# A change to a kernel

A Trainium2 kernel in raw Bass. Each change is traced through the code before it is run; then its result is given, and at the end why.

## The inputs

From the reference program:

~~~python
D_MODEL = 1024
BATCH = 1
SEQ = 1024
DEPTH = 2
GRID_W = 64
CTX_LEN = 256
N_MIXERS = 3
N_MOD = 6
EPS = 1e-6
F32 = jnp.float32
GLA_HEADS = 4
GLA_DK = D_MODEL // 2
GLA_DV = D_MODEL
GLA_HK = GLA_DK // GLA_HEADS
GLA_HV = GLA_DV // GLA_HEADS
GLA_GATE_RANK = 16
GLA_TAU = 16.0
GLA_CHUNK = 64
GLA_IN = 2 * GLA_DK + 2 * GLA_DV
MLA_HEADS = 8
MLA_NOPE = 128
MLA_ROPE = 64
MLA_QK = MLA_NOPE + MLA_ROPE
MLA_V = 128
MLA_Q_RANK = 256
MLA_KV_RANK = 128
MLA_IN = MLA_Q_RANK + MLA_KV_RANK + MLA_ROPE
MLA_QBLOCK = 128
ROPE_THETA = 10000.0
SSM_INNER = 2 * D_MODEL
SSM_HEADDIM = 64
SSM_HEADS = SSM_INNER // SSM_HEADDIM
SSM_STATE = 128
SSM_GROUPS = 4
SSM_CONV = 3
SSM_CHUNK = 64
SSM_BC = SSM_GROUPS * SSM_STATE
SSM_XBC = SSM_INNER + 2 * SSM_BC
SSM_IN = SSM_INNER + SSM_XBC + 2 * SSM_HEADS
FFN_HIDDEN = 2816
FFN_CONV = 3
N_GLA = len(range(0, DEPTH, N_MIXERS))
N_MLA = len(range(1, DEPTH, N_MIXERS))
N_SSM = len(range(2, DEPTH, N_MIXERS))
~~~

The reference program's inputs, by name, type and shape:

~~~text
x: float32 [1, 1024, 1024]
c: float32 [1, 1024]
ctx: float32 [1, 256, 1024]
c_ctx: float32 [1024]
ada_w: float32 [2, 1024, 6144]
ada_b: float32 [2, 6144]
norm_mix_w: float32 [2, 1024]
norm_ffn_w: float32 [2, 1024]
ffn_w_up: float32 [2, 1024, 5632]
ffn_conv_w: float32 [2, 3, 5632]
ffn_conv_b: float32 [2, 5632]
ffn_w_down: float32 [2, 2816, 1024]
gla_w_in: float32 [1, 1024, 3072]
gla_w_g1: float32 [1, 2, 1024, 16]
gla_w_g2: float32 [1, 2, 16, 512]
gla_b_g: float32 [1, 2, 512]
gla_norm_w: float32 [1, 256]
gla_w_out: float32 [1, 1024, 1024]
mla_w_in: float32 [1, 1024, 448]
mla_q_a_norm: float32 [1, 256]
mla_w_uq: float32 [1, 256, 1536]
mla_kv_a_norm: float32 [1, 128]
mla_w_ukv: float32 [1, 128, 2048]
mla_q_norm: float32 [1, 192]
mla_k_norm: float32 [1, 192]
mla_w_out: float32 [1, 1024, 1024]
ssm_w_in: float32 [0, 1024, 5184]
ssm_conv_w: float32 [0, 3, 3072]
ssm_conv_b: float32 [0, 3072]
ssm_dt_bias: float32 [0, 2, 32]
ssm_a_log: float32 [0, 2, 32]
ssm_d: float32 [0, 32]
ssm_norm_w: float32 [0, 2048]
ssm_w_out: float32 [0, 2048, 1024]
~~~

## The kernel

This version passes the check below. Parts that the changes do not touch are left out, as marked.

~~~python
import itertools
from contextlib import ExitStack, contextmanager
import numpy as np
import concourse.bass as bass
from concourse import mybir
F32 = mybir.dt.float32
F32R = mybir.dt.float32r
ACT = mybir.ActivationFunctionType
ALU = mybir.AluOpType
AX = mybir.AxisListType
P = 128
D = 1024
KD = D // P
CTX, SEQ = 256, 1024
# ... lines 15 to 17 left out
BANK = 512
KB = 1024
GH, GDK, GDV = 4, 128, 256
# ... lines 21 to 37 left out
BOTH_SEQ = ((0, CTX, 1), (CTX, T, 0))
# ... lines 39 to 43 left out
class Chip:
# ... lines 45 to 48 left out
        self.psf = self.ps[:, :, :].rearrange("p b n -> p (b n)")
        self.total = self.at("squares_total", 218, [P, T])
    def at(self, name, kb, shape, dt=F32):
        self.n += 1
        return self.nc.alloc_sbuf_tensor_at(f"{name}_{self.n}", shape, dt, offset=int(kb * KB))
    def sem(self, name):
        self.n += 1
        self.stage_sems.append(self.nc.alloc_semaphore(name=f"{name}_{self.n}"))
        return self.stage_sems[-1]
# ... lines 58 to 64 left out
    def sems(self, *names):
        return [self.sem(n) for n in names]
class Modulation:
    FIRST, REST0 = 16, 32
    def __init__(self, c, adaw_d):
        self.c, self.adaw_d = c, adaw_d
        c.mod = c.at("mod", 17, [P, 96, 2])
        c.normw = c.at("normw", 17.75, [P, 4, KD])
        c.ones = c.at("ones", 18, [P, P])
        c.ident = c.at("ident", 18.5, [P, P])
        c.eps = c.at("eps", 19, [P, 1])
        c.q_scale = c.at("q_scale", 20.5, [P, 2 * GH])
        self.cond = c.at("cond", 91, [P, 2, D])
        self.bias = c.at("adab", 99, [P, 96])
# ... lines 79 to 98 stand in the diff
                act.dma_start(x[:, k, :], x_d[:, k, :]).then_inc(x_in[k], 16)
                if k == 0:
# ... lines 101 to 124 stand in the diff
        w_in = [c.sem(f"adaw_ring{s}") for s in range(slots)]
        mod_set = c.sem("mod_set")
        ends = list(itertools.accumulate(len(conds(n)) for n in blocks))
        def load(sp, tile):
            if tile == 0 and opened is not None:
                sp.wait_ge(*opened)
            for i in range(tile * len(blocks) // tiles, (tile + 1) * len(blocks) // tiles):
                if i >= slots:
                    sp.wait_ge(mod_set, ends[i - slots])
                sp.dma_start(raw[:, i % slots, :], self.adaw_d[blocks[i]]).then_inc(w_in[i % slots], 16)
        @block.vector
        def _(dve):
            done = 0
            for i, n in enumerate(blocks):
                dve.wait_ge(w_in[i % slots], 16 * (i // slots + 1))
                for j in conds(n):
                    if done:
                        dve.wait_ge(mod_set, done)
                    self.dot(dve, raw[:, i % slots, :], n, j, junk).then_inc(mod_set, 1)
# ... lines 144 to 150 stand in the diff
    wide = c.at("wide", kb, [P, 3, T])
    summing = total is None
    if summing:
        total = c.at("total", kb + 20, [P, T])
    rstd = c.at("rstd", kb + 25, [P, T])
    gain = c.at("gain", 20.75, [P, KD, 2])
    gain_set, squared, added, summed, logged, rstd_set, scaled, hi_set, low_first, lo_set = c.sems(
        "gain_set", "squared", "added", "summed", "logged", "rstd_set", "scaled", "hi_set", "low_first",
        "lo_set")
    ns = len(seqs)
    base = layer * 48 + which * 24
    groups = ALL if first == 0 else LATENT
    pad = lead(groups)
    latent_rstd = c.psf[:, 6 * BANK:6 * BANK + SEQ]
# ... lines 165 to 167 left out
    def _(act):
        act.preload_act_table_set("natural_log_exp_and_others")
        for k in range(KD if summing else 0):
            if k >= 2:
                act.wait_ge(added, k - 1)
            if x_in is not None:
                act.wait_ge(x_in[k], 16)
# ... lines 175 to 177 left out
        else:
            act.wait_ge(added, KD)
            act.wait_ge(eps_set, 3)
        act.activation(total[:, span], c.psf[:, pad:pad + n], ACT.Ln, scale=1.0 / D,
                       bias=c.eps[:, :]).then_inc(logged, 1)
        act.wait_ge(logged, 1)
        if first < CTX:
            act.activation(rstd[:, first:CTX], total[:, first:CTX], ACT.Exp, scale=-0.5).then_inc(rstd_set, 1)
        act.activation(latent_rstd, total[:, CTX:T], ACT.Exp, scale=-0.5).then_inc(rstd_set, 1)
        act.wait_ge(gain_set, 1)
        for k in range(KD):
            for q, (a, b, j) in enumerate(seqs):
                act.wait_ge(scaled, ns * k + q + 1)
                act.activation(h_hi[:, k, a:b], wide[:, k % 3, a:b], ACT.Identity,
                               bias=c.mod[:, base + k, j:j + 1]).then_inc(hi_set, 1)
    @block.vector
    def _(dve):
        nj = len(seqs)
        dve.scalar_tensor_tensor(gain[:, :, 0:nj], c.mod[:, base + 8:base + 16, 0:nj], 1.0,
                                 c.normw[:, 2 * layer + which, :].unsqueeze(2).broadcast_to([P, KD, nj]),
                                 ALU.add, ALU.mult).then_inc(gain_set, 1)
        for k in range(KD if summing and x_in is None else 0):
# ... lines 200 to 202 left out
            else:
                dve.wait_ge(added, k)
                dve.tensor_tensor(total[:, span], total[:, span], wide[:, k % 2, span],
                                  ALU.add).then_inc(added, 1)
# ... lines 207 to 214 left out
        dve.wait_ge(rstd_set, 2 if first < CTX else 1)
        dve.wait_ge(gain_set, 1)
        scale(0)
        for k in range(KD):
            if k + 1 < KD:
                scale(k + 1)
            for q, (a, b, j) in enumerate(seqs):
                dve.wait_ge(hi_set, ns * k + q + 1)
                low = dve.scalar_tensor_tensor(h_lo[:, k, a:b], wide[:, k % 3, a:b], c.mod[:, base + k, j:j + 1],
                                               h_hi[:, k, a:b].bitcast(F32), ALU.add, ALU.subtract)
                low.then_inc(lo_set if q == ns - 1 else low_first, 1)
    @block.tensor
    def _(pe):
        if x_in is not None:
            pe.wait_ge(consts_in, 48)
            for k in range(KD):
                pe.wait_ge(squared, k + 1)
                for t, m in groups:
# ... lines 233 to 238 stand in the diff
        for t, m in groups:
            mm = pe.matmul(c.psf[:, pad + t - first:pad + t - first + m], c.ones[:, :], total[:, t:t + m],
                           start=True, stop=True)
        mm.then_inc(summed, 1)
    return lo_set
def weight_tiles(c, kb, kt):
    return (c.at("w_raw", kb, [P, 2, kt, P]), c.at("w_hi", kb + kt, [P, 2, kt, P], F32R),
            c.at("w_lo", kb + 2 * kt, [P, 2, kt, P], F32R))
def place_weights(c, block, w_d, kb, kt, freed):
    raw, w_hi, w_lo = weight_tiles(c, kb, kt)
    w_in, hi_set, split = c.sems("placed_in", "placed_hi_set", "placed_split")
    @block.sync
    def _(sp):
        sp.wait_ge(*freed)
        sp.dma_start(raw[:, :, :, :], w_d[0:2].rearrange("s p k n -> p s k n")).then_inc(w_in, 16)
    @block.gpsimd
    def _(pool):
        pool.wait_ge(w_in, 16)
        for s in range(2):
            pool.tensor_scalar(w_hi[:, s, :, :], raw[:, s, :, :], 1.0, 1.0, ALU.mult, ALU.mult
                               ).then_inc(hi_set, 1)
            pool.wait_ge(hi_set, s + 1)
# ... lines 261 to 268 stand in the diff
        "w_hi_set", "w_split", "tile_done", "tile_read", "squared", "squares_added")
    copied = [c.sem(f"copied{s}") for s in range(2)]
    spilled = c.sem("spilled")
    span = slice(groups[0][0], T)
    w_in = [c.sem(f"w_in{s}") for s in range(2)]
    n, pad = sum(m for _, m in groups), lead(groups)
    @block.sync
# ... lines 276 to 283 stand in the diff
            return
        with sp.Fori(have, tiles // 2, 1) as i:
            for s in range(2):
                sp.wait_ge(split, i * 2 + s + 1)
                sp.dma_start(raw[:, s, :, :], w_d[i * 2 + s]).then_inc(w_in[s], 16)
        if beside is not None and on == "scalar":
            sp.dma_start(*beside).then_inc(copied[0], 16)
            sp.wait_ge(copied[0], 16)
    @block.gpsimd
    def _(pool):
        pool.sem_inc(split, 2 + 2 * have)
        with pool.Fori(have, tiles // 2, 1) as i:
            for s in range(2):
                pool.wait_ge(w_in[s], (i + (1 - have)) * 16)
                pool.wait_ge(done, i * 2 + s + 1)
                pool.nop(nofuse=True)
                pool.tensor_scalar(w_hi[:, s, :, :], raw[:, s, :, :], 1.0, 1.0, ALU.mult,
                                   ALU.mult).then_inc(hi_set, 1)
                pool.wait_ge(hi_set, i * 2 + (s + 1 - 2 * have))
                pool.tensor_tensor(w_lo[:, s, :, :], raw[:, s, :, :],
                                   w_hi[:, s, :, :].bitcast(F32), ALU.subtract).then_inc(split, 1)
    @block.tensor
    def _(pe):
        pe.sem_inc(done, 2)
        def product(s, k, at, t, m):
            for a, b in split_passes(w_hi, w_lo, x_hi, x_lo):
                mm = pe.matmul(c.psf[:, at:at + m], a[:, s, k, :], b[:, k, t:t + m],
                               start=(k == 0 and a is w_hi and b is x_hi), stop=(k == kt - 1 and a is w_lo))
# ... lines 312 to 317 stand in the diff
                    for t, m in groups:
                        mm = product(s, k, 3 * s * BANK + pad + t - groups[0][0], t, m)
                    if k == kt - 1:
                        mm.then_inc(done, 1)
        if tokens is not None:
            turn, finished, value = tokens
            def share(g, work):
                t, m = groups[g]
                for s, k in work:
                    mm = product(s, k, 3 * s * BANK + pad + t, t, m)
                    if g == len(groups) - 1 and k == kt - 1:
                        mm.then_inc(done, 1)
            work = [(s, k) for s in range(2) for k in range(kt)]
            for n in range(groups[0][1] // P):
                turn(pe, n)
            pe.wait_ge(split, 4)
# ... lines 334 to 343 left out
        with pe.Fori(0 if ready is None and tokens is None else 1, tiles // 2, 1) as i:
            for s in range(2):
                pe.wait_ge(split, i * 2 + s + 3)
# ... lines 347 to 351 left out
    if beside is not None and on == "vector":
        @block.scalar
        def _(act):
# ... lines 355 to 359 left out
            if squares is not None:
# ... lines 361 to 371 left out
                if spill is not None:
                    act.wait_ge(spilled, 16 * tiles)
    @engine_of(block, on)
    def _(eng):
        eng.sem_inc(read, 2)
        def tile(i, s):
# ... lines 378 to 380 left out
            evacuate(eng, i * 2 + s, c.psf[:, 3 * s * BANK + pad:3 * s * BANK + pad + n]).then_inc(read, 1)
# ... lines 382 to 385 left out
        else:
            _, sq, total = squares
            def add(m, slot):
# ... lines 389 to 406 left out
def low_rank_weights(c, block, wg1_d, kb):
    raw = c.at("wg1", kb, [P, KD, 64])
    w_hi = c.at("wg1_hi", kb + 2, [P, KD, 64], F32R)
    w_lo = c.at("wg1_lo", kb + 4, [P, KD, 64], F32R)
    w_in, hi_set, split = c.sems("wg1_in", "wg1_hi_set", "wg1_split")
    @block.scalar
    def _(act):
        act.dma_start(raw[:, :, :], wg1_d).then_inc(w_in, 16)
    @block.gpsimd
    def _(pool):
        pool.wait_ge(w_in, 16)
        pool.tensor_scalar(w_hi[:, :, :], raw[:, :, :], 1.0, 1.0, ALU.mult, ALU.mult).then_inc(hi_set, 1)
        pool.wait_ge(hi_set, 1)
        pool.tensor_tensor(w_lo[:, :, :], raw[:, :, :], w_hi[:, :, :].bitcast(F32),
                           ALU.subtract).then_inc(split, 1)
    return w_hi, w_lo, split
def gla_low_rank(c, block, weights, h_hi, h_lo, g1, psum_read):
    w_hi, w_lo, split = weights
    pad = lead(ALL)
    done, ones_set, read = c.sems("g1_done", "g1_ones", "g1_read")
    @block.gpsimd
    def _(pool):
        pool.memset(g1[:, :], 1.0).then_inc(ones_set, 1)
    @block.tensor
    def _(pe):
        pe.wait_ge(split, 1)
        pe.wait_ge(*psum_read)
        for t, m in ALL:
            for k in range(KD):
                for a, b in split_passes(w_hi, w_lo, h_hi, h_lo):
                    mm = pe.matmul(c.psf[0:64, pad + t:pad + t + m], a[:, k, :], b[:, k, t:t + m],
                                   start=(k == 0 and a is w_hi and b is h_hi),
                                   stop=(k == KD - 1 and a is w_lo))
        mm.then_inc(done, 1)
    @block.scalar
    def _(act):
        act.wait_ge(done, 1)
        act.wait_ge(ones_set, 1)
        for q in (0, 32):
            act.activation(g1[q:q + RANK, :], c.psf[q:q + RANK, pad:pad + T], ACT.Copy).then_inc(read, 1)
def first_value_weights(c, block, wvr_d, w_read, ring_read):
    W = 256
    raw = c.at("wvr_raw", 61, [P, 2, KD, W])
    w_hi = c.at("wvr_hi", 181, [P, 2, KD, W], F32R)
    w_lo = c.at("wvr_lo", 197, [P, 2, KD, W], F32R)
    w_in, hi_set, split = c.sems("wvr0_in", "wvr0_hi_set", "wvr0_split")
    @block.sync
    def _(sp):
        sp.wait_ge(*w_read)
        sp.dma_start(raw[:, 0, :, :], wvr_d[0]).then_inc(w_in, 16)
    @block.gpsimd
    def _(pool):
        pool.wait_ge(w_in, 16)
        pool.wait_ge(*ring_read)
        pool.tensor_scalar(w_hi[:, 0, :, :], raw[:, 0, :, :], 1.0, 1.0, ALU.mult, ALU.mult).then_inc(hi_set, 1)
        pool.wait_ge(hi_set, 1)
        pool.tensor_tensor(w_lo[:, 0, :, :], raw[:, 0, :, :], w_hi[:, 0, :, :].bitcast(F32),
                           ALU.subtract).then_inc(split, 1)
# ... lines 465 to 476 left out
def gla_values(c, wvr_d, vr_d, h_hi, h_lo, modulate, weights, gates, g1, w2_d, tree_d):
    nc, W, RING = c.nc, 256, 5
    tiles = 2 * D // W
    raw, w_hi, w_lo = weights
    out = c.at("vr_out", 218, [P, RING, W])
    hi_set, split, done, read, small, tree_set = c.sems("wvr_hi_set", "wvr_split", "vr_done", "vr_read", "w2_in",
                                                        "tree_set")
    w_in = [c.sem(f"wvr_in{s}") for s in range(2)]
    stored = [c.sem(f"vr_stored{q}") for q in range(RING)]
    g1_copied, gate_done, gate_read, neg_set, exp_set, log_set, lg_set, lgh_set, lg_split = c.sems(
        "g1_copied", "gate_done", "gate_read", "neg_set", "exp_set", "log_set", "lg_set", "lgh_set", "lg_split")
    tree_in = c.sem("tree_in")
# ... lines 489 to 492 left out
    with c.stage() as block:
        load_more, modulated = modulate.later(block, range(48, 96), lambda n: (0, 1) if n < 64 else (0,), 3, 77,
                                              c.psf[:, 6 * BANK:8 * BANK], tiles)
        @block.sync
        def _(sp):
            for m in range(tiles):
                if m:
                    sp.wait_ge(split, m + 1)
                    sp.dma_start(raw[:, m % 2, :, :], wvr_d[m]).then_inc(w_in[m % 2], 16)
                load_more(sp, m)
            sp.wait_ge(split, tiles + 2)
            sp.wait_ge(*modulated)
            sp.dma_start(gates.tree_raw[:, :], tree_d).then_inc(tree_in, 16)
            sp.wait_ge(done, free(tiles - 2, NT))
            sp.dma_start(gates.w2[:, :], w2_d).then_inc(small, 16)
        @block.gpsimd
        def _(pool):
            pool.sem_inc(split, 3)
            for m in range(1, tiles):
                s = m % 2
                pool.wait_ge(w_in[s], (m + 1) // 2 * 16)
                pool.wait_ge(done, m * NT + 1)
                pool.nop(nofuse=True)
                pool.tensor_scalar(w_hi[:, s, :, :], raw[:, s, :, :], 1.0, 1.0, ALU.mult,
                                   ALU.mult).then_inc(hi_set, 1)
                pool.wait_ge(hi_set, m)
                pool.tensor_tensor(w_lo[:, s, :, :], raw[:, s, :, :],
                                   w_hi[:, s, :, :].bitcast(F32), ALU.subtract).then_inc(split, 1)
            pool.wait_ge(tree_in, 16)
            pool.tensor_scalar(gates.tree[:, :, :], gates.tree_raw[:, :].rearrange("p (a b) -> p a b", a=2),
                               1.0, 1.0, ALU.mult, ALU.mult).then_inc(tree_set, 1)
        @block.tensor
        def _(pe):
            def tokens(i, s, t):
# ... lines 527 to 556 left out
        def _(act):
# ... lines 558 to 560 left out
            def tokens(i, u, function):
# ... lines 562 to 602 left out
        def _(dve):
            for d in range(2):
                dve.wait_ge(gate_read, d + 1)
                if d:
                    dve.wait_ge(lg_split, d)
                dve.scalar_tensor_tensor(gates.lg[:, :], gates.x[:, :], -1.0, gates.x[:, :], ALU.mult, ALU.min
                                         ).then_inc(neg_set, 1)
                dve.wait_ge(log_set, d + 1)
                dve.scalar_tensor_tensor(gates.lg[:, :], gates.x[:, :], 0.0, gates.lg[:, :], ALU.min,
                                         ALU.subtract).then_inc(lg_set, 1)
                dve.wait_ge(lgh_set, d + 1)
                dve.tensor_tensor(gates.lg_lo[:, d, :], gates.lg[:, :], gates.lg_hi[:, d, :].bitcast(F32),
                                  ALU.subtract).then_inc(lg_split, 1)
# ... lines 616 to 659 left out
        def _(sp):
            sp.dma_start(mask[:, :, :], mask_d).then_inc(mask_in, 16)
            for at, sem in ((slice(0, 2), v_first), (slice(2, NT), v_rest)):
                sp.dma_start(v[:, at, :], vr_d[at, :, 0:D].rearrange("t p n -> p t n")).then_inc(sem, 16)
            sp.dma_start(w2[:, :], w2_d).then_inc(w2_in, 16)
        @block.gpsimd
        def _(pool):
            def body(pool, s, chunk, nxt, prev, fresh, prev_fresh):
                for u in range(U):
                    d, h = divmod(u, GH)
                    pool.wait_ge(e_set, s * U + (u + 1))
                    pool.wait_ge(turned, s * U + (u + 1))
                    for lo, hi in zip(PARTS, PARTS[1:]):
                        pool.tensor_tensor(
                            kd[u % 2][:, lo * P:hi * P].rearrange("p (b t) -> p b t", t=P),
                            e[:, u % 2, (LEVEL + lo) * P:(LEVEL + hi) * P].rearrange("p (b t) -> p b t", t=P),
                            qk[:, GH + h, bass.ds(chunk[d] * P, P)].unsqueeze(1).broadcast_to([P, hi - lo, P]),
                            ALU.mult).then_inc(k_set, 1)
            steps(pool, body)
# ... lines 679 to 925 left out
def gla_finish(c, block, o, y_hi, y_lo, gnorm_d, vr_d):
# ... lines 927 to 930 left out
    junk = c.at("squares", 103, [P, GH, GDV])
    r = c.at("r", 151, [P, 2, D])
    y = c.at("y", 159, [P, 2, D])
    small, squared, logged, rs_set, normed, gated, turned, hi_set, lo_set = c.sems(
        "small", "squared", "logged", "rs_set", "normed", "gated", "y_turned", "y_hi_set", "y_lo_set")
    r_in = [c.sem(f"r_in{s}") for s in range(2)]
    def tiles(eng, ahead, behind):
# ... lines 938 to 947 left out
    def _(sp):
        sp.dma_start(gnorm[:, :], gnorm_d.broadcast_to([P, GDV])).then_inc(small, 16)
    @block.scalar
    def _(act):
        act.preload_act_table_set("natural_log_exp_and_others")
        act.sem_inc(squared, GH)
        def sums(i, s):
# ... lines 955 to 1014 left out
HK = KD // 2
PAIRS = FT // 2
RING = 3
# ... lines 1018 to 1029 left out
def block_ffn(c, block, layer, resid, first, seqs, wup_d, conv_d, wdn_d, blocks_d, spill_d, out_d, squares):
# ... lines 1031 to 1049 left out
    raw = c.at("up_raw", 181, [P, 2, KD, P])
    s1, s2 = c.at("w_sum1", 189, [P, HK, P]), c.at("w_sum2", 191, [P, HK, P])
    w_hi = [c.at(f"w_hi{q}", 193 + 4 * q, [P, HK, P], F32R) for q in range(RING)]
    w_lo = [c.at(f"w_lo{q}", 195 + 4 * q, [P, HK, P], F32R) for q in range(RING)]
# ... lines 1054 to 1088 left out
        at = V0 if half else G0
# ... lines 1090 to 1106 left out
    def down_steps(eng, q, body, head, after=None):
# ... lines 1108 to 1233 left out
    def _(pool):
# ... lines 1235 to 1240 left out
        def split(f, s, pos, count, source):
# ... lines 1242 to 1319 left out
    def _(pe):
        for at, m in pieces(V0, n):
# ... lines 1322 to 1379 left out
        def ready(s):
# ... lines 1381 to 1418 left out
    def _(act):
# ... lines 1420 to 1440 left out
        def centre(f, half):
            act.activation(y[:, half, :], u(half), ACT.Identity,
                           scale=cw[:, bass.ds(f * 8 + (half * 4 + 1), 1)],
                           bias=cw[:, bass.ds(f * 8 + (half * 4 + 3), 1)]).then_inc(centred, 1)
# ... lines 1445 to 1500 left out
        ready = (None, None, s3_set, None, s2_set, s1_set, s4_set)
# ... lines 1502 to 1566 left out
    def _(dve):
# ... lines 1568 to 1572 left out
        if ns > 1:
            dve.tensor_tensor(shift_ctx[:, :, :], c.mod[:, base:base + KD, 1:2], c.mod[:, base:base + KD, 0:1],
                              ALU.subtract).then_inc(gain_set, 1)
# ... lines 1576 to 1584 left out
        def low_part(pos, k, source, bias):
# ... lines 1586 to 1588 left out
            if bias is None:
                dve.tensor_tensor(x_lo[name][:, k, :], source[:, k, :], hi, ALU.subtract).then_inc(x_split, 1)
# ... lines 1591 to 1599 left out
        def first_gate(f):
            dve.wait_ge(moved, f * 3 + 1)
            dve.wait_ge(product_done, f * 7 + (2 + RING))
            dve.tensor_tensor(slot(G0), slot(G0), ua[:, :], ALU.add).then_inc(mixed, 1)
        def second_gate(f):
            dve.wait_ge(moved, f * 3 + 3)
            dve.tensor_tensor(slot(G0 + W), slot(G0 + W), ua[:, :], ALU.add).then_inc(mixed, 1)
        def second_value(f, part):
# ... lines 1608 to 1613 left out
            dve.tensor_tensor(ub[:, at:at + m], here, ub[:, at:at + m], ALU.add).then_inc(mixed, 1)
            dve.wait_ge(mixed, f * sums_n + (3 + 2 * part))
            dve.tensor_tensor(here, here, ua[:, at:at + m], ALU.add).then_inc(mixed, 1)
        def first_value(f):
            dve.wait_ge(product_done, f * 7 + (7 + RING))
            dve.wait_ge(mixed, f * sums_n + (sums_n - 1))
            dve.tensor_tensor(slot(V0), slot(V0), ub[:, :], ALU.add).then_inc(mixed, 1)
# ... lines 1621 to 1652 left out
        def taps(f, half):
            dve.wait_ge(centred, f * 2 + (half + 1))
            for a, b, _ in seqs:
                a, b = a - first, b - first
                dve.scalar_tensor_tensor(
                    y[:, half, a + 1:b], u(half)[:, a:b - 1], cw[:, bass.ds(f * 8 + half * 4, 1)],
                    y[:, half, a + 1:b], ALU.mult, ALU.add).then_inc(tap, 1)
            dve.wait_ge(tap, f * tap_n + ns * (half + 1))
            behind = cw[:, bass.ds(f * 8 + (half * 4 + 2), 1)]
            if half == 0:
                for a, b, _ in seqs:
                    a, b = a - first, b - first
                    dve.scalar_tensor_tensor(y[:, 0, a:b - 1], u(0)[:, a + 1:b], behind, y[:, 0, a:b - 1],
                                             ALU.mult, ALU.add).then_inc(gate_read, 1)
            else:
                dve.scalar_tensor_tensor(late[:, 0:n - 1], late[:, 1:n], behind, y[:, 1, 0:n - 1],
                                         ALU.mult, ALU.add).then_inc(tap, 1)
# ... lines 1670 to 1677 left out
        def join(f, parity, pair):
            dve.wait_ge(kept, f + 1)
            if parity == 0:
                dve.wait_ge(block_out[3], pair * 16 + 16)
                dve.tensor_tensor(t1[:, :], late[:, W:n], even[:, 0:W], ALU.subtract).then_inc(joined, 1)
            else:
                dve.wait_ge(block_out[2], pair * 16 + 16)
                dve.wait_ge(joined, pair * 4 + 5)
                dve.tensor_tensor(t2[:, :], late[:, W:n], t1[:, :], ALU.subtract).then_inc(joined, 1)
                dve.wait_ge(block_out[5], pair * 16 + 16)
                dve.tensor_tensor(t3[:, :], late[:, W:n], even[:, W:n], ALU.subtract).then_inc(joined, 1)
                dve.wait_ge(block_out[6], pair * 16 + 16)
                dve.wait_ge(joined, pair * 4 + 6)
                dve.tensor_tensor(t4[:, :], late[:, 0:W], t2[:, :], ALU.subtract).then_inc(joined, 1)
# ... lines 1692 to 1713 left out
        def add(q, m):
# ... lines 1715 to 1743 left out
        def total_up(q):
            col = int(TO[q][-1][1]) - 1
            for m in range(HK):
# ... lines 1747 to 1752 left out
                dve.tensor_tensor(c.total[:, at:at + W], c.total[:, at:at + W], sq[:, m, :], ALU.add
                                  ).then_inc(totalled, 1)
        for q in range(1, 7):
            down_steps(dve, q, low_step, 2, {0: adds, 1: total_up} if squares and q > 3 else {0: adds})
        adds(6)
        if squares:
            total_up(6)
def load_store(c, pairs):
    done = c.sem("copied")
    with c.stage() as block:
        @block.sync
        def _(sp):
            for dst, src in pairs:
                sp.dma_start(dst, src).then_inc(done, 16)
            sp.wait_ge(done, 16 * len(pairs))
def gla_layer(c, a, x0):
    h_hi = c.at("h0_hi", 101, [P, KD, T], F32R)
    h_lo = c.at("h0_lo", 141, [P, KD, T], F32R)
    qk = c.at("qk", 21, [P, 2 * GH, T])
    g1 = c.at("g1", 213, [64, T])
    def keep(act, m, ps):
        return act.activation(qk[:, bass.ds(m, 1), :], ps.unsqueeze(1), ACT.Copy,
# ... lines 1775 to 1787 stand in the diff
    gla_values(c, a["wvr"], a["vr"], h_hi, h_lo, modulate, weights, gates, g1, a["w2"], a["tree"])
    v = c.at("v", 71, [P, NT, D])
    o = c.at("o", 111, [P, NT, D])
    gla_scan(c, qk, v, o, g1, gates, a["mask"], a["w2"], a["vr"])
    y_hi = c.at("y_hi", 21, [P, KD, T], F32R)
    y_lo = c.at("y_lo", 61, [P, KD, T], F32R)
    resid = c.at("resid", 141, [P, KD, T])
    with c.stage() as block:
        tokens = gla_finish(c, block, o, y_hi, y_lo, a["gnorm"], a["vr"])
        add_projection(c, block, a["wgo"], y_hi, y_lo, resid, ALL, BOTH_SEQ, 0, 181, (resid[:, :, :], a["xT"]),
                       c.total, tokens=tokens, spill=a["spill0"])
    return resid
def add_projection(c, block, w_d, y_hi, y_lo, resid, groups, seqs, layer, kb, load, total, ready=None,
                   tokens=None, placed=None, spill=None):
    first = groups[0][0]
    added = c.sem("resid_added")
    sq = c.at("resid_sq", kb + 3 * KD, [P, 2, T])
    def evacuate(dve, m, ps):
        for a, b, j in seqs:
            r = resid[:, bass.ds(m, 1), a:b]
            last = dve.scalar_tensor_tensor(
                r, ps[:, a - first:b - first].unsqueeze(1),
# ... lines 1810 to 1813 left out
    project(c, block, w_d, KD, KD, y_hi, y_lo, groups, kb, evacuate, on="vector", beside=load,
            squares=(resid, sq, total), ready=ready, tokens=tokens, placed=placed, spill=spill)
def block_layer(c, a, layer, resid, first, seqs, out_d=None):
# ... lines 1817 to 1820 left out
def mla_constants(c, block, a):
# ... lines 1822 to 1824 left out
    consts_in = c.sem("consts_in")
    @block.sync
    def _(sp):
        pairs = ((qa[:, :], a["qa"]), (kva[:, :], a["kva"]), (norms[:, 0:2], a["qn"]), (norms[:, 2:4], a["kn"]),
                 (half[:, :], a["eye"][2]), (fold[:, :], a["eye"][3]), (rope[:, :], a["rope"]))
        for dst, src in pairs:
            sp.dma_start(dst, src).then_inc(consts_in, 16)
        sp.wait_ge(consts_in, 16 * len(pairs))
    return qa, kva, norms, half, fold, rope
def mla_latents(c, block, raw, cq_hi, cq_lo, ckv, ckv_hi, ckv_lo, k_pe, pe_sq, consts):
# ... lines 1835 to 1841 left out
    squared, summed, logged, rstd_set, full_set, hi_set, lo_set, rotated, folded, copied = c.sems(
# ... lines 1843 to 1847 left out
    def _(act):
        for j in range(4):
            act.activation(sq[:, j, :], raw[:, j, :], ACT.Square).then_inc(squared, 1)
        for n, (at, width) in enumerate(((A, Q_RANK), (B, P))):
            act.wait_ge(summed, n + 1)
            act.activation(total[:, n, :], c.psf[:, at:at + T], ACT.Ln, scale=1.0 / width,
                           bias=c.eps[:, :]).then_inc(logged, 1)
        for n in range(2):
            act.wait_ge(logged, n + 1)
            act.activation(rstd[:, n, :], total[:, n, :], ACT.Exp, scale=-0.5).then_inc(rstd_set, 1)
        act.wait_ge(summed, 3)
        act.activation(pe_sq[:, :], c.psf[:, A:A + T], ACT.Copy).then_inc(copied, 1)
        act.wait_ge(folded, 1)
        act.activation(k_pe[:, :], c.psf[:, B:B + T], ACT.Copy).then_inc(copied, 1)
    @block.tensor
    def _(pe):
        def total_of(at, w, tiles):
            for t, m in KEYS:
                for j in tiles:
                    mm = pe.matmul(c.psf[:, at + t:at + t + m], w[:, :], sq[:, j, t:t + m],
                                   start=(j == tiles[0]), stop=(j == tiles[-1]))
            mm.then_inc(summed, 1)
        pe.wait_ge(squared, 4)
        total_of(A, c.ones, (0, 1))
        total_of(B, c.ones, (2,))
        pe.wait_ge(logged, 1)
        total_of(A, half, (3,))
        pe.wait_ge(logged, 2)
        pe.wait_ge(rotated, 1)
        for t, m in KEYS:
            mm = pe.matmul(c.psf[:, B + t:B + t + m], fold[:, :], turn[:, t:t + m], start=True, stop=True)
        mm.then_inc(folded, 1)
    @block.vector
    def _(dve):
        dve.scalar_tensor_tensor(turn[:, :], raw[:, 3, :], norms[:, 3:4], rope[:, :], ALU.mult, ALU.mult
                                 ).then_inc(rotated, 1)
        dve.wait_ge(rstd_set, 1)
        for j in range(2):
            dve.scalar_tensor_tensor(full[:, j, lat], raw[:, j, lat], qa[:, j:j + 1], rstd[:, 0, lat],
                                     ALU.mult, ALU.mult).then_inc(full_set, 1)
        dve.wait_ge(rstd_set, 2)
        dve.scalar_tensor_tensor(ckv[:, :], raw[:, 2, :], kva[:, :], rstd[:, 1, :], ALU.mult, ALU.mult
                                 ).then_inc(full_set, 1)
        for j in range(2):
            dve.wait_ge(hi_set, j + 1)
            dve.tensor_tensor(cq_lo[:, j, :], full[:, j, lat], cq_hi[:, j, :].bitcast(F32),
                              ALU.subtract).then_inc(lo_set, 1)
        dve.wait_ge(hi_set, 3)
        dve.tensor_tensor(ckv_lo[:, :], ckv[:, :], ckv_hi[:, :].bitcast(F32), ALU.subtract
                          ).then_inc(lo_set, 1)
    def rounding(pool):
        for j in range(3):
            pool.wait_ge(full_set, j + 1)
            dst, src = (cq_hi[:, j, :], full[:, j, lat]) if j < 2 else (ckv_hi[:, :], ckv[:, :])
            pool.tensor_scalar(dst, src, 1.0, 1.0, ALU.mult, ALU.mult).then_inc(hi_set, 1)
# ... lines 1903 to 1912 left out
def attention(c, block, a, cq_hi, cq_lo, ckv, ckv_hi, ckv_lo, k_pe, pe_sq, rope, norms, o2, latents):
# ... lines 1914 to 1943 left out
    (wv_in, wk_in, wq_in, w_hi_set, w_split, consts_set, piece_done, act_read, dve_read, k_sq_set, k_logged,
     k_rstd_set, k_normed, kp_set, k_hi_set, k_lo_set, q_sq_set, q_added, q_hi_set, q_pe_hi_set, fold_in, k_lo_zero,
     q_rstd_set, v_hi_set) = c.sems(
# ... lines 1947 to 1949 left out
    (s_done, max_set, neg_set, p_set, inv_set, normed, turned, pth_set, ptl_set, pv_done, o_set) = c.sems(
# ... lines 1951 to 1968 left out
    def column(t, key):
# ... lines 1970 to 1977 left out
    def _(sp):
        def load(h, slot):
            sp.dma_start(wk[:, :], a["wukv"][h, :, 0:P]).then_inc(wk_in, 16)
            sp.dma_start(wq[:, :, :], a["wuq"][h]).then_inc(wq_in, 16)
            if begins(h):
                sp.wait_ge(*rope_read)
            else:
                sp.wait_ge(piece_done, (h - 1) * NP + number("v", 0) + 1)
            sp.dma_start(wv[:, slot, :], a["wukv"][h, :, P:2 * P]).then_inc(wv_in, 16)
        def body(h, slot, follows):
            if follows:
                sp.wait_ge(w_split, h * 2 + 2)
                load(h + 1, 1 - slot)
        load(0, 0)
        sp.wait_ge(*latents_set)
        sp.dma_start(fold[:, :], a["eye"][3]).then_inc(fold_in, 16)
        heads(sp, body)
    @block.gpsimd
    def _(pool):
        def prepare(h, step, part, slot):
# ... lines 1998 to 2037 left out
            elif step == "q_pe":
                pool.wait_ge(q_sq_set, h * 4 + SQUARES["q_pe", part])
                squares = q_sq[part]
# ... lines 2041 to 2267 left out
    def _(dve):
# ... lines 2269 to 2277 left out
        def prepare(h, step, part, slot):
# ... lines 2279 to 2306 left out
            elif step == "q_fold":
                dve.wait_ge(q_pe_hi_set, h * 2 + (part + 1))
                dve.tensor_tensor(q_hi[ROPE:P, 1, half], work[ROPE:P, :], q_hi[ROPE:P, 1, half].bitcast(F32),
                                  ALU.subtract).then_inc(dve_read, 1)
# ... lines 2311 to 2363 left out
def mla_layer(c, a, resid):
    h_hi = c.at("h1_hi", 21, [P, KD, T], F32R)
    h_lo = c.at("h1_lo", 61, [P, KD, T], F32R)
    raw = c.at("latents", 101, [P, 4, T])
    def keep(act, m, ps):
        return act.activation(raw[:, bass.ds(m, 1), :], ps.unsqueeze(1), ACT.Copy)
    with c.stage() as block:
        ready = normalise(c, block, 1, 0, resid, h_hi, h_lo, 101, 0, BOTH_SEQ, c.total)
# ... lines 2372 to 2382 left out
    with c.stage() as block:
# ... lines 2384 to 2386 left out
        placed = place_weights(c, block, a["wmo"], 181, KD, pieces)
    y_hi = c.at("y1_hi", 53, [P, KD, T], F32R)
    y_lo = c.at("y1_lo", 93, [P, KD, T], F32R)
    with c.stage() as block:
        ready = split_outputs(c, block, o2, y_hi, y_lo)
        add_projection(c, block, a["wmo"], y_hi, y_lo, resid, LATENT, LATENT_SEQ, 1, 181,
                       (resid[:, :, CTX:T], a["spill"]), c.total, ready, placed=placed, spill=a["spill1"])
def split_outputs(c, block, o2, y_hi, y_lo):
    hi_set, lo_set = c.sems("y_hi_set", "y_lo_set")
    @block.scalar
    def _(act):
        for k in range(MH):
            act.activation(y_hi[:, k, CTX:T], o2[:, k, :], ACT.Copy).then_inc(hi_set, 1)
    @block.vector
    def _(dve):
        for k in range(MH):
            dve.wait_ge(hi_set, k + 1)
            dve.tensor_tensor(y_lo[:, k, CTX:T], o2[:, k, :], y_hi[:, k, CTX:T].bitcast(F32), ALU.subtract
                              ).then_inc(lo_set, 1)
    return lo_set
def build(nc, a, out):
    with ExitStack() as ctx:
        c = Chip(nc, ctx)
        x0 = c.at("x0", 21, [P, KD, T])
# ... lines 2411 to 2434 left out
def rope_table():
    n = ROPE // 4
    inv = np.float32(10000.0) ** (-np.arange(n, dtype=np.float32) / np.float32(n))
    at = np.arange(SEQ)
    ang = np.concatenate([(at // 64)[:, None].astype(np.float32) * inv,
                          (at % 64)[:, None].astype(np.float32) * inv], axis=1)
    cos, sin = np.cos(ang).T, np.sin(ang).T
    table = np.zeros((P, T), np.float32)
    table[:ROPE, :CTX] = 1.0
    table[:ROPE, CTX:] = np.concatenate([cos, cos])
    table[ROPE:, CTX:] = np.concatenate([-sin, sin])
    return table
def tiles_of(w, width):
    k, m = w.shape
    return np.ascontiguousarray(w.reshape(k // P, P, m // width, width).transpose(2, 1, 0, 3))
def columns(v):
    return np.ascontiguousarray(v.reshape(-1, P).T)
def swapped(a):
    h = a.shape[-1] // 2
    return np.concatenate([a, a[..., h:], a[..., :h]], axis=-1)
def lay_out(i):
    i = {k: np.asarray(v) for k, v in i.items()}
    tokens = np.concatenate([i["ctx"][0], i["x"][0]])
    a = {}
# ... lines 2459 to 2464 stand in the diff
    half = np.zeros((P, P), np.float32)
    half[:ROPE] = 1.0
    fold = np.tile(np.eye(ROPE, dtype=np.float32), (2, 2))
    a["eye"] = np.stack([np.ones((P, P), np.float32), np.eye(P, dtype=np.float32), half, fold])
    w = i["gla_w_in"][0]
    dk = GH * GDK
    a["wqk"] = tiles_of(w[:, :2 * dk], P)
    a["wvr"] = tiles_of(w[:, 2 * dk:], 256)
    g1 = np.zeros((D, 64), np.float32)
    w2 = np.zeros((64, dk), np.float32)
    for d in range(2):
        g1[:, 32 * d:32 * d + RANK] = i["gla_w_g1"][0, d]
        w2[32 * d:32 * d + RANK] = i["gla_w_g2"][0, d]
        w2[32 * d + RANK] = i["gla_b_g"][0, d]
    a["wg1"] = tiles_of(g1, 64)[0]
    a["w2"] = w2
    a["tree"], a["mask"] = tree_constants()
    a["gnorm"] = i["gla_norm_w"].reshape(1, GDV)
    a["wgo"] = tiles_of(i["gla_w_out"][0], P)
    for n in range(2):
        up = i["ffn_w_up"][n].reshape(D, 2, FT, P).transpose(0, 2, 1, 3).reshape(D, -1)
# ... lines 2486 to 2505 left out
def kernel(**inputs):
# ... lines 2507 to 2510 left out
    drams = {k: nc.dram_tensor(f"in_{k}", v.shape, F32, kind="ExternalInput").ap()
             for k, v in arrays.items()}
    drams["vr"] = nc.dram_tensor("vr", (NT, P, 2 * D), F32).ap()
    drams["spill"] = nc.dram_tensor("spill", (P, KD, SEQ), F32).ap()
    drams["spill0"] = nc.dram_tensor("spill0", (P, KD, T), F32).ap()
    drams["blocks0"] = nc.dram_tensor("blocks0", (7, PAIRS, P, T // 2), F32).ap()
    drams["spill1"] = nc.dram_tensor("spill1", (P, KD, SEQ), F32).ap()
    drams["blocks1"] = nc.dram_tensor("blocks1", (7, PAIRS, P, SEQ // 2), F32).ap()
# ... lines 2519 to 2523 left out
~~~

## The check

Each version is built for the chip and then run in the instruction-level simulator with its race detector on. The run must end, and the outputs must be finite and agree with the reference within bounds. A version can fail by a data race, a semaphore race, a deadlock, NaN or inf, wrong values, a read of memory that it has not written, or a refusal by the build. The simulator fills memory that was never written with NaN and refuses most reads of bytes that still belong to an earlier tile.

## Change 1, to the kernel above

~~~diff
--- before.py
+++ after.py
@@ -79,20 +79,26 @@
     def dot(self, dve, w, n, j, junk):
         return dve.tensor_tensor_reduce(junk, w, self.cond[:, j, :], 1.0, self.bias[:, n:n + 1],
                                         ALU.mult, ALU.add, self.c.mod[:, n, j:j + 1])
-    def first(self, block, x, x_d, cond_d, adab_d, normw_d, ones_d):
+    def first(self, block, x, x_d, cond_d, adab_d, normw_d, ones_d, first_d, column_d, wqk_d, w_raw):
         c = self.c
-        raw = c.at("adaw_first", 101, [P, self.FIRST, D])
-        junk = c.at("adaw_product", 211, [P, 2, D])
-        bias_in, cond_in, consts_in, cond_set, mod_set, eps_set = c.sems(
-            "adab_in", "cond_in", "consts_in", "cond_set", "mod_set", "eps_set")
+        raw = c.at("adaw_first", 101, [P, self.FIRST, KD, P])
+        column = c.at("cond_column", 211, [P, KD, 2])
+        bias_in, cond_in, column_in, consts_in, column_set, multiplied, mod_set, eps_set = c.sems(
+            "adab_in", "cond_in", "column_in", "consts_in", "column_set", "mod_multiplied", "mod_set", "eps_set")
         x_in = [c.sem(f"x_in{k}") for k in range(KD)]
         w_in = [c.sem(f"adaw_in{n}") for n in range(self.FIRST)]
+        qk_in = [c.sem(f"wqk_in{s}") for s in range(2)]
+        sums = c.psf[:, 4 * BANK:4 * BANK + 2 * self.FIRST].rearrange("p (n j) -> p n j", j=2)
         @block.sync
         def _(sp):
+            sp.dma_start(column[:, :, :], column_d).then_inc(column_in, 16)
             sp.dma_start(self.cond[:, :, :], cond_d.broadcast_to([P, 2, D])).then_inc(cond_in, 16)
             sp.dma_start(self.bias[:, :], adab_d).then_inc(bias_in, 16)
             for n in range(self.FIRST):
-                sp.dma_start(raw[:, n, :], self.adaw_d[n]).then_inc(w_in[n], 16)
+                sp.dma_start(raw[:, n, :, :], first_d[n]).then_inc(w_in[n], 16)
+                if n in (9, 11):
+                    s = (n - 9) // 2
+                    sp.dma_start(w_raw[:, s, :, :], wqk_d[s]).then_inc(qk_in[s], 16)
         @block.scalar
         def _(act):
             for k in range(KD):
@@ -101,24 +107,32 @@
                     for dst, src in ((c.ones[:, :], ones_d[0]), (c.normw[:, :, :], normw_d),
                                      (c.ident[:, :], ones_d[1])):
                         act.dma_start(dst, src).then_inc(consts_in, 16)
+            act.wait_ge(column_in, 16)
+            act.activation(column[:, :, :], column[:, :, :], ACT.Silu).then_inc(column_set, 1)
             act.wait_ge(cond_in, 16)
-            act.activation(self.cond[:, :, :], self.cond[:, :, :], ACT.Silu).then_inc(cond_set, 1)
+            act.activation(self.cond[:, :, :], self.cond[:, :, :], ACT.Silu)
         @block.vector
         def _(dve):
             dve.memset(c.eps[:, :], EPS).then_inc(eps_set, 1)
             dve.memset(c.q_scale[:, 0:GH], GDK ** -0.5).then_inc(eps_set, 1)
             dve.memset(c.q_scale[:, GH:2 * GH], 1.0).then_inc(eps_set, 1)
             dve.wait_ge(bias_in, 16)
-            dve.wait_ge(cond_set, 1)
-            for n in range(self.FIRST):
-                dve.wait_ge(w_in[n], 16)
-                for j in range(2):
-                    if n:
-                        dve.wait_ge(mod_set, 2 * n + j - 1)
-                    self.dot(dve, raw[:, n, :], n, j, junk[:, j, :]).then_inc(mod_set, 1)
-            dve.wait_ge(mod_set, 2 * self.FIRST)
+            dve.wait_ge(multiplied, self.FIRST)
+            dve.tensor_tensor(c.mod[:, 0:self.FIRST, :], sums,
+                              self.bias[:, 0:self.FIRST].unsqueeze(2).broadcast_to([P, self.FIRST, 2]), ALU.add
+                              ).then_inc(mod_set, 1)
+            dve.wait_ge(mod_set, 1)
             dve.wait_ge(consts_in, 48)
-        return x_in, consts_in, eps_set
+        def multiply(pe, k):
+            if k == 0:
+                pe.wait_ge(column_set, 1)
+            for n in range(2 * k, 2 * k + 2):
+                pe.wait_ge(w_in[n], 16)
+                for q in range(KD):
+                    mm = pe.matmul(sums[:, n, :], raw[:, n, q, :], column[:, q, :], start=(q == 0),
+                                   stop=(q == KD - 1))
+                mm.then_inc(multiplied, 1)
+        return x_in, consts_in, eps_set, multiply, qk_in
     def later(self, block, blocks, conds, slots, kb, junk, tiles, opened=None):
         c = self.c
         raw = c.at("adaw_ring", kb, [P, slots, D])
@@ -144,7 +158,7 @@
                     done += 1
         return load, (mod_set, ends[-1])
 def normalise(c, block, layer, which, x, h_hi, h_lo, kb, first, seqs, total=None, x_in=None, consts_in=None,
-              eps_set=None):
+              eps_set=None, between=None):
     nc = c.nc
     n = T - first
     span = slice(first, T)
@@ -233,6 +247,7 @@
                     mm = pe.matmul(c.psf[:, pad + t - first:pad + t - first + m], c.ones[:, :],
                                    wide[:, k % 2, t:t + m], start=(k == 0), stop=(k == KD - 1))
                 mm.then_inc(added, 1)
+                between(pe, k)
             return
         if summing:
             pe.wait_ge(added, KD)
@@ -261,8 +276,21 @@
             pool.tensor_tensor(w_lo[:, s, :, :], raw[:, s, :, :], w_hi[:, s, :, :].bitcast(F32),
                                ALU.subtract).then_inc(split, 1)
     return raw, w_hi, w_lo
+def split_placed(c, block, tiles, w_in):
+    raw, w_hi, w_lo = tiles
+    hi_set, split = c.sems("placed_hi_set", "placed_split")
+    @block.gpsimd
+    def _(pool):
+        for s in range(2):
+            pool.wait_ge(w_in[s], 16)
+            pool.tensor_scalar(w_hi[:, s, :, :], raw[:, s, :, :], 1.0, 1.0, ALU.mult, ALU.mult
+                               ).then_inc(hi_set, 1)
+            pool.wait_ge(hi_set, s + 1)
+            pool.tensor_tensor(w_lo[:, s, :, :], raw[:, s, :, :], w_hi[:, s, :, :].bitcast(F32),
+                               ALU.subtract).then_inc(split, 1)
+    return split
 def project(c, block, w_d, tiles, kt, x_hi, x_lo, groups, kb, evacuate, on="scalar", beside=None,
-            squares=None, ready=None, tokens=None, load_more=None, placed=None, spill=None):
+            squares=None, ready=None, tokens=None, load_more=None, placed=None, spill=None, placed_split=None):
     raw, w_hi, w_lo = placed or weight_tiles(c, kb, kt)
     have = 0 if placed is None else 1
     hi_set, split, done, read, squared, summed = c.sems(
@@ -276,8 +304,11 @@
     def _(sp):
         if load_more is not None:
             for m in range(tiles):
-                sp.wait_ge(split, m + 1)
-                sp.dma_start(raw[:, m % 2, :, :], w_d[m]).then_inc(w_in[m % 2], 16)
+                if m >= 2 * have:
+                    if placed_split is not None:
+                        sp.wait_ge(placed_split, 2)
+                    sp.wait_ge(split, m + 1)
+                    sp.dma_start(raw[:, m % 2, :, :], w_d[m]).then_inc(w_in[m % 2], 16)
                 if m:
                     load_more(sp, m - 1)
             load_more(sp, tiles - 1)
@@ -312,6 +343,8 @@
             return mm
         if ready is not None:
             pe.wait_ge(split, 4)
+            if placed_split is not None:
+                pe.wait_ge(placed_split, 2)
             for k in range(kt):
                 pe.wait_ge(ready, k + 1)
                 for s in range(2):
@@ -1775,13 +1808,17 @@
                               scale=c.q_scale[:, bass.ds(m, 1)])
     modulate = Modulation(c, a["adaw"])
     with c.stage() as block:
-        x_in, consts_in, eps_set = modulate.first(block, x0, a["xT"], a["cond"], a["adab"], a["normw"], a["eye"])
+        placed = weight_tiles(c, 61, KD)
+        x_in, consts_in, eps_set, multiply, qk_in = modulate.first(
+            block, x0, a["xT"], a["cond"], a["adab"], a["normw"], a["eye"], a["adaw_first"], a["column"], a["wqk"],
+            placed[0])
         low_rank = low_rank_weights(c, block, a["wg1"], 85)
-        ready = normalise(c, block, 0, 0, x0, h_hi, h_lo, 181, 0, BOTH_SEQ, None, x_in, consts_in, eps_set)
+        placed_split = split_placed(c, block, placed, qk_in)
+        ready = normalise(c, block, 0, 0, x0, h_hi, h_lo, 181, 0, BOTH_SEQ, None, x_in, consts_in, eps_set, multiply)
         load_more, modulated = modulate.later(block, range(16, 48), lambda n: (0, 1), 4, 181,
                                               c.psf[:, 6 * BANK:8 * BANK], 2 * GH, (ready, KD))
         psum_read, split = project(c, block, a["wqk"], 2 * GH, KD, h_hi, h_lo, ALL, 61, keep, ready=ready,
-                                   load_more=load_more)
+                                   load_more=load_more, placed=placed, placed_split=placed_split)
         gla_low_rank(c, block, low_rank, h_hi, h_lo, g1, psum_read)
         weights = first_value_weights(c, block, a["wvr"], split, modulated)
     gates = ScanGates(c)
@@ -2459,6 +2496,9 @@
     a["xT"] = np.ascontiguousarray(tokens.reshape(T, KD, P).transpose(2, 1, 0))
     a["cond"] = np.ascontiguousarray(np.stack([i["c"][0], i["c_ctx"]])[None])
     a["adaw"] = np.ascontiguousarray(np.concatenate([i["ada_w"][n].T for n in range(2)]).reshape(96, P, D))
+    a["adaw_first"] = tiles_of(i["ada_w"][0][:, :Modulation.FIRST * P], P)
+    a["column"] = np.ascontiguousarray(
+        np.stack([i["c"][0], i["c_ctx"]]).reshape(2, KD, P).transpose(2, 1, 0))
     a["adab"] = columns(i["ada_b"].reshape(-1))
     norms = np.stack([i["norm_mix_w"][0], i["norm_ffn_w"][0], i["norm_mix_w"][1], i["norm_ffn_w"][1]])
     a["normw"] = np.ascontiguousarray(norms.reshape(4, KD, P).transpose(2, 0, 1))
~~~

### Trace

1. The hunks in order.
- `first`: `raw` becomes [P,16,KD,P] at 101, `column` at 211 replaces `junk`, `cond_set` goes, and `column_in`, `column_set`, `multiplied` and `qk_in` are new. `sums` is 32 columns of PSUM at 4*BANK.
- `first`, sync: loads `column`, `first_d[n]` and two wqk tiles.
- `first`, scalar: Silu on `column`; Silu on `cond` loses its increment.
- `first`, vector: 32 dots become one add. `multiply` is a PE helper.
- `normalise`: `between(pe, k)` after each `added`.
- `split_placed`: Pool splits the two placed tiles.
- `project`: SP skips tiles 0 and 1; PE waits `placed_split`.
- `gla_layer` and `lay_out`: wiring, plus `adaw_first` and `column`.

2. Layouts. `tiles_of` on a [1024, 2048] weight gives reshape (8,128,16,128) and transpose (2,1,0,3), so (16,128,8,128). `first_d[n]` is then [p,q,m], which matches `raw[:, n, :, :]`. `column` is (2,8,128) transposed to (128,8,2). For block n, the matmul sums over p and q of W[q*128+p, n*128+m] * silu(c_j)[q*128+p]. That equals the old dot against row n*128+m of `ada_w[0].T`, and the output is [128,2], matching mod[:, n, :]. The bias was the dot's seed; it is now added by `self.bias[:, 0:FIRST].unsqueeze(2).broadcast_to(...)`. Values agree, and the operands are full fp32.

3. Operand legality. lhsT [128,128] and rhs [128,2] lie in SBUF, and the output is fp32 in PSUM within one bank. The DVE add takes one PSUM input and one SBUF input, within the Trainium skill's limit of one PSUM tensor input per VectorE instruction. It writes SBUF.

4. Does accumulation in bank 4 disturb the open groups of `normalise`? The squares accumulate over k = 0..7 from column `pad + t - first`, 1280 columns. `pad` comes from an unprinted `lead`, but `project` puts slot 1 at 3*BANK + pad, so one set spans three banks, 0 to 2. `start` clears written-bits only in its own 2 KiB bank, as the Trainium skill states of PSUM, so banks 0 to 2 keep theirs. Inside bank 4, block n runs q = 0..7 to the end before block n+1 starts. Finished columns keep data when the bits are cleared, and nothing adds to them later.

5. Can an engine collide in bank 4? DVE reads `sums` after `dve.wait_ge(multiplied, self.FIRST)`. The increments sit on the q = 7 matmul of each n: k=0 gives 2, k=3 gives 8, k=7 gives 16. PE then returns from `normalise` and stops in `project` at `pe.wait_ge(ready, k + 1)`. `ready` is `lo_set`, incremented by DVE after its add and after `mod_set`. Slot 1 of `project` covers bank 4, but its first write is behind that wait. ACT works in banks 0 to 2 and 6 to 7 meanwhile. No overlap is left.

6. Does the PE interleave hang? At k=0 PE waits `squared` 1, multiplies, increments `added`, then waits `column_set`, `w_in[0]` and `w_in[1]`. ACT does Silu on `column` before any square, and its wait `column_in` is met by SP's first DMA. SP has no wait in that block. ACT's k=2 square waits `added` 1, already raised before `between`. At k=7 PE needs `w_in[14]` and `w_in[15]`. DVE, waiting for 16, is not needed by the squares here: its summing loop runs only when `x_in is None`. Everything drains.

7. Who reads and overwrites the SBUF regions? `raw` is 16*8*128*4 = 65,536 bytes, 101 to 165. `h_hi` (101 to 141) and `h_lo` (141 to 181) cover it. ACT writes `h_hi` after `gain_set`, which DVE raises after `mod_set` 1, itself after `multiplied` 16; `h_lo` follows. `column` at 211 takes 64 bytes, right after `rstd` (206 to 211) and below `g1` at 213. The placed tiles take 61 to 85; x0 ends at 21 + 40 = 61 and `wg1` starts at 85. All are disjoint while live.

8. Same-engine reads: the add writes `c.mod`, and `dve.wait_ge(mod_set, 1)` comes before `gain`. `gain` reads mod 8..15 and ACT's bias reads mod 0..7, both inside 0..15. `consts_in` is still waited for `normw`, and `bias_in` for the bias.

9. The removed `cond_set`: who orders Silu on `cond` against `later`'s dots on DVE? The instruction carries no increment. Later ACT instructions do: `logged`, `rstd_set`, `hi_set`. DVE waits `rstd_set` 2 and `hi_set` before its part of `later`. The Trainium skill calls the ScalarE queue strict FIFO. Is an earlier instruction's result taken as covered by a later one's increment? The printed code relies on it on DVE: with two sequences, the first `low` piece increments only `low_first`, while PE waits only `lo_set` and reads the whole of `h_lo[:, k, :]`. ACT likewise is in order, so the covering increment holds, though this is the thinnest ordering in the diff. The input side has `act.wait_ge(cond_in, 16)`.

10. Placed weights, first trips. SP issues tile 0 at n=9 with s=0 and tile 1 at n=11 with s=1. Pool waits `qk_in[s]`, rounds, waits its own `hi_set`, subtracts and raises `placed_split`. Pool's earlier `wg1` work needs a DMA that ACT issues after its Silus, so it comes. In `project`, have=1: Pool does `sem_inc(split, 4)`, so PE's wait for 4 passes at once, and `pe.wait_ge(placed_split, 2)` carries the real dependence.

11. SP in `project`: m=0 does nothing and m=1 calls `load_more(0)`, which waits `ready` 8. At m=2 SP waits `placed_split` 2 and `split` 3 (holds at 4), then loads raw slot 0, which both Pool reads have left. At m=3 it waits 4. At m=4 it waits 5, raised by Pool's i=1, s=0 subtract of tile 2. At m=7 it waits 8, from tile 5. Each reload follows the reads of its slot.

12. Pool loop i=1..3: i=1 waits `w_in[s]` 16, met by tile 2 or 3; i=3 waits 48, met by the third load. `done` for i=1, s=0 is 3: two from PE's `sem_inc` plus tile 0's last matmul in the `ready` branch. `hi_set` there is 2 + (1 - 2) = 1, the first increment. `split` ends at 4 + 6 = 10, equal to the old 2 + 8, so a returned count keeps its meaning; the return itself is left out. PE's Fori starts at 1 and waits 5 and 6, as raised.

13. Could `load_more` cycle with the missing loads? Tile 1 blocks wait `mod_set` of blocks 0..3, which DVE raises once its normalise work ends and the ring loads land. SP has issued those at m=1. DVE does not wait on `project` for that. No cycle appears.

14. Weighing: layouts, banks, counts and overwrites all close. The riskiest new access is the DVE dot on `cond` after an uncounted Silu, closed by `dve.wait_ge(rstd_set, 2 if first < CTX else 1)` over the FIFO ACT queue. The forecast is a pass, with some doubt over that order and the unprinted lines.

Verdict before the run: it passes the check (chance of passing: 82 in 100).

### Result

The version passed the check. It also gave the right result on a Trainium2 chip.

## Why change 1 passed

A near version failed with a data race:

~~~text
RaceCondition: Single-core race (core 0)
READ(w_lo_17_66) without proper synchronization with prior op WRITE(w_lo_17_66) which is Pool instruction #11, but this READ is only synchronized with Pool instructions through #10.
Prior Instruction I-140 :  PL TensorTensor wait:S[placed_hi_set_60]>=2 out=[dt.float32r@w_lo_17_66_set+1024:[[2048, 128], [1, 1024]]] in=[dt.float32@w_raw_15_64_set+1024:[[2048, 128], [1, 1024]], dt.float32@w_hi_16_65_set+1024:[[2048, 128], [1, 1024]]] op=AluOpType.subtract  update:S[placed_split_61]++1
[cut]
~~~

From that version to this one:

~~~diff
--- before.py
+++ after.py
@@ -291,5 +291,5 @@
     return split
 def project(c, block, w_d, tiles, kt, x_hi, x_lo, groups, kb, evacuate, on="scalar", beside=None,
-            squares=None, ready=None, tokens=None, load_more=None, placed=None, spill=None):
+            squares=None, ready=None, tokens=None, load_more=None, placed=None, spill=None, placed_split=None):
     raw, w_hi, w_lo = placed or weight_tiles(c, kb, kt)
     have = 0 if placed is None else 1
@@ -306,4 +306,6 @@
             for m in range(tiles):
                 if m >= 2 * have:
+                    if placed_split is not None:
+                        sp.wait_ge(placed_split, 2)
                     sp.wait_ge(split, m + 1)
                     sp.dma_start(raw[:, m % 2, :, :], w_d[m]).then_inc(w_in[m % 2], 16)
@@ -342,4 +344,6 @@
         if ready is not None:
             pe.wait_ge(split, 4)
+            if placed_split is not None:
+                pe.wait_ge(placed_split, 2)
             for k in range(kt):
                 pe.wait_ge(ready, k + 1)
@@ -1815,5 +1819,5 @@
                                               c.psf[:, 6 * BANK:8 * BANK], 2 * GH, (ready, KD))
         psum_read, split = project(c, block, a["wqk"], 2 * GH, KD, h_hi, h_lo, ALL, 61, keep, ready=ready,
-                                   load_more=load_more, placed=placed)
+                                   load_more=load_more, placed=placed, placed_split=placed_split)
         gla_low_rank(c, block, low_rank, h_hi, h_lo, g1, psum_read)
         weights = first_value_weights(c, block, a["wvr"], split, modulated)
~~~

The change is most easily broken at the handover of the two placed weight tiles. With `placed` given, `have` is 1, so Pool in `project` executes `pool.sem_inc(split, 2 + 2 * have)`, raising `split` to 4 before its loop. The wait `pe.wait_ge(split, 4)` therefore passes on that credit. Pool reaches the credit after `split_placed` in program order, but the `sem_inc` does not wait for the last subtract, so it does not show that slot 1 of `w_lo` has been written. The line that carries the dependence is `pe.wait_ge(placed_split, 2)`, the count that the two subtracts raise.

The near version lacked that wait. Its message names the write: I-140, a Pool TensorTensor that waits for `placed_hi_set_60` >= 2, writes the second slot of `w_lo_17_66` and updates `placed_split_61`. The printed part does not name the reader, but in the printed code only PE's `product` reads these `w_lo` tiles. The message says the read is synchronised with Pool only through #10, and this write is #11, which fits a `split` credit that Pool issues after its wait for `placed_hi_set` but without waiting for that subtract's completion.

`sp.wait_ge(placed_split, 2)` guards the same gap on the other side: for m = 3, `sp.wait_ge(split, m + 1)` needs 4, also met by the credit, while Pool may still read slot 1 of `raw`. No run shows that wait missing alone. The rule comes from the code and the message: a credited count does not by itself show completion of work that the crediting engine has not waited for or drained.

The trace in hindsight. The forecast was right. Step 10 decided it: `split` passes on a credit and `placed_split` "carries the real dependence"; step 11 covers the reload side.

Step 14 ranks the `cond` Silu as riskiest, but the near version's run shows that the placed tiles were the place that broke. The pass settles, for the checker, step 9's doubt that a later increment on the ACT queue covers the uncounted Silu.

Steps 4 and 12 rest partly on left-out lines: `lead` and the return of `project`.

One phrase is too strong: step 10's "passes at once". Pool reaches that `sem_inc` only after issuing the work of `split_placed`, and the message shows the read ordered behind Pool through #10; only the last subtract was uncovered.

To carry over. When work on the first tiles moves to another producer in the same stage and the consumer's semaphore is credited with a `sem_inc` in its place, check that every consumer and every reload of those buffers also waits on the new producer's own completion count, or is otherwise ordered after that producer's completion.
